# A change to a kernel

A Trainium2 kernel in raw Bass. Each change is traced through the code before it is run; then its result is given, and at the end why.

## The inputs

From the reference program:

~~~python
D_MODEL = 1024
BATCH = 1
SEQ = 512
DEPTH = 1
D_MIX = D_MODEL
D_LRU = D_MIX // 2
LRU_HEADS = 8
LRU_HEAD_DIM = D_LRU // LRU_HEADS
CONV_WIDTH = 4
LRU_C = 8.0
D_FOURIER = D_MIX - D_LRU
FOURIER_GROUPS = 4
FOURIER_GROUP_DIM = D_FOURIER // FOURIER_GROUPS
D_IN_PROJ = 2 * D_LRU + D_FOURIER
N_EXPERTS = 16
CAPACITY_FACTOR = 2
D_FF_EXPERT = 2 * D_MODEL
EPS = 1e-6
CHUNK = 64
LEFT_CHUNKS = 8
BAND_CHUNKS = LEFT_CHUNKS + 1
BAND = BAND_CHUNKS * CHUNK
N_HEADS = 8
HEAD_DIM = 64
ATTN_WIDTH = N_HEADS * HEAD_DIM
MAX_REL = 128
N_REL = CHUNK + MAX_REL
ATTN_SCALE = 1.0 / math.sqrt(HEAD_DIM)
NEG_INF = -1e30
SSM_WIDTH = 512
SSM_GROUP = 16
SSM_GROUPS = SSM_WIDTH // SSM_GROUP
SSM_STATE = 64
DT_MIN = 0.001
DT_MAX = 0.1
NORM_EPS = 1e-6
IN_COLS = 4 * ATTN_WIDTH + 2 * SSM_WIDTH + 2 * D_MODEL
SPLITS = list(np.cumsum([ATTN_WIDTH, ATTN_WIDTH, ATTN_WIDTH, ATTN_WIDTH, SSM_WIDTH, SSM_WIDTH, D_MODEL])[:])
_drawn_inputs = setup_inputs
def setup_inputs(seed=0):
    out = dict(first_inputs(seed))
    for name, value in second_inputs(seed + 1).items():
        if name != "x":
            out[name + "_2"] = value
    return out
def setup_inputs(seed=0):
    import zlib
    import numpy as np
    out = dict(_drawn_inputs(seed))
    spreads = {}
    factors = {'norm1_g': 3.136,
     'conv_b': 2.914,
     'lru_ba_f': 8.0,
     'lru_bx_f': 8.0,
     'lru_ba_b': 8.0,
     'lru_bx_b': 8.0,
     'norm2_g': 3.665,
     'normf_g': 2.712,
     'norm_gain_2': 8.0,
     'rel_bias_2': 8.0,
     'ssm_a_re_2': 64.0,
     'ssm_a_im_2': 64.0,
     'ssm_log_dt_2': 64.0,
     'ssm_b_re_2': 64.0,
     'ssm_b_im_2': 64.0,
     'ssm_c_re_2': 64.0,
     'ssm_c_im_2': 64.0,
     'b_glu_2': 53.947,
     'gate_bias_2': 40.359,
     'final_gain_2': 7.792}
    for name, (base, spread) in spreads.items():
        noise = np.random.default_rng([zlib.crc32(name.encode()), seed]).standard_normal(out[name].shape)
        drawn = base * np.exp(spread * noise) if base else spread * noise
        out[name] = __import__('jax').numpy.asarray(drawn.astype(out[name].dtype))
    for name, factor in factors.items():
        out[name] = (out[name] * factor).astype(out[name].dtype)
    return out
~~~

## The kernel

This version passes the check below. Parts that the changes do not touch are left out, as marked.

~~~python
from contextlib import ExitStack
import numpy as np
import concourse.bass as bass
from concourse import mybir
f32, f32r = mybir.dt.float32, mybir.dt.float32r
ALU = mybir.AluOpType
ACT = mybir.ActivationFunctionType
AX = mybir.AxisListType.X
P = 128
S = 512
D = 1024
TT = S // P
KT = D // P
LRU = D // 2
CT = LRU // P
# ... lines 16 to 18 left out
CAP = 2 * S // NE
# ... lines 20 to 34 left out
TWO_PI = 2 * np.pi
PI_HI = 6.28125
PI_MID = float(np.float32(np.round((TWO_PI - PI_HI) * 2 ** 20) / 2 ** 20))
PI_LO = float(np.float32(TWO_PI - PI_HI - PI_MID))
ROUND = 1.5 * 2 ** 23
SBUF = 53200
# ... lines 41 to 47 stand in the diff
EARLY = 3
MOE_END = B1_UNITS + NE * E_UNITS
COLS = [("g1", KT), ("g2", KT), ("gb2", KT), ("conv_w", CONV * CT), ("conv_b", CT),
        ("bias_lru", 4 * CT), ("lam", 2 * CT), ("b_glu", KT), ("gate_b", 2 * KT),
        ("a_re", GP), ("a_im", GP), ("log_dt", GP), ("skip", CT), ("rb_far", HEADS),
        ("w_router", KT * 2 * NE), ("g2w", KT)]
COL, NCOLS = {}, 0
for _name, _w in COLS:
# ... lines 56 to 61 stand in the diff
        self.uses, self.told, self.of, self.turn = [0] * 8, [0] * 8, {}, 0
    def add(self, name, bank=None, unit=None):
        if bank is None:
            bank = self.turn
            self.turn = (self.turn + 1) % 8
        if unit is None:
            self.told[bank] += 1
            end = (self.bank_full[bank], self.told[bank])
        else:
            end = (self.unit_used, unit + 1)
        self.of[name] = (bank, self.uses[bank], end)
        self.uses[bank] += 1
    def bank(self, name):
        return self.of[name][0]
# ... lines 76 to 79 left out
def build(nc, x, cols_d, cst_d, wbd_d, w_in, dft_s, w_out, w_gate, w_up, w_down, gf_d, w_in2, relp,
          bc_d, w_glu, w_ao, w_so, w_out2, gfin_d, out, u_dram, y_dram, x_dram):
    with ExitStack() as ctx:
        base = (nc.sbuf_base + 31) // 32 * 32
        ends = {}
        def area(name, off, *shape, parts=P, dtype=f32):
            n = int(np.prod(shape))
            assert off >= 0 and off + n <= SBUF, (name, off + n)
            ends[name] = off + -(-n // 8) * 8
            v = nc.alloc_sbuf_tensor_at(name, [P, n], dtype, offset=base + 4 * off)[0:parts, :]
            if len(shape) == 1:
                return v
            letters = "abcd"[:len(shape)]
            return v.rearrange(f"p ({' '.join(letters)}) -> p {' '.join(letters)}",
                               **dict(zip(letters[1:], shape[1:])))
        def area_r(name, off, *shape):
            return area(name, off, *shape, dtype=f32r)
        def flat(v):
            return v.rearrange("p a b -> p (a b)")
        ring = [area(f"ring{s}", s * UNIT, UNIT) for s in range(RING)]
        ring_r = [area_r(f"ring{s}_r", s * UNIT, UNIT) for s in range(RING)]
        wide = [area(f"wide{s}", s * WIDE, WIDE) for s in range(WIDE_RING)]
        xres = area("xres", RING * UNIT, TT, D)
        nrm = area("nrm", ends["xres"], TT, D)
        hT = area("hT", ends["nrm"], KT, S)
        hT_hi = area_r("hT_hi", ends["nrm"], KT, S)
        hT_lo = area_r("hT_lo", ends["xres"], KT, S)
# ... lines 107 to 112 left out
        Z = ends["kneg"]
        ident, dft, slotrow = cst[:, 0:P], cst[:, P:3 * P], cst[:, 3 * P:3 * P + CAP]
        group_of = cst[:, 3 * P + CAP:NCST]
        def col(name, i=0, n=1):
            return cols[:, COL[name] + i:COL[name] + i + n]
        mixT = area("mixT", Z, 2 * CT, S)
# ... lines 119 to 130 stand in the diff
        gsel = area("gsel", ends["sel"], TT, 2, CAP)
        gselT = area("gselT", ends["gsel"], TT, P)
        xinT = area("xinT", ends["gselT"], KT, CAP)
# ... lines 134 to 145 left out
        early = [area(f"early{i}", ends["eo"] + i * WIDE, WIDE) for i in range(EARLY - 1)]
        early.append(area(f"early{EARLY - 1}", ends["nrm"], WIDE))
        qT = area("qT", 0, CT, S)
        kT = area("kT", (RING2 + 3) * UNIT, CT, S)
# ... lines 150 to 186 left out
        za_lo, y_lo, ys_lo, ga_lo = (area_r(f"{n}_lo", ends[n] - w * S, w, S)
                                     for n, w in (("zaT", CT), ("qT", CT), ("kT", CT), ("gaT", KT)))
        assert ends["ga_hi"] <= ends["bbd"]
        yT = qT
        ysT = kT
        bank = [ctx.enter_context(nc.psum_tensor(f"bank{b}", [P, 512], f32)) for b in range(8)]
        def sem(name):
            return ctx.enter_context(nc.semaphore(name))
        ring_full = [sem(f"ring_full{s}") for s in range(RING)]
        wide_full = [sem(f"wide_full{s}") for s in range(WIDE_RING)]
        early_in = [sem(f"early_in{i}") for i in range(EARLY)]
        unit_used = sem("unit_used")
        w_hi, w_lo = sem("w_hi"), sem("w_lo")
        hi_ready, lo_ready = sem("hi_ready"), sem("lo_ready")
        x_saved, x_back = sem("x_saved"), sem("x_back")
        bank_full = [sem(f"bank_full{b}") for b in range(8)]
        bank_read = [sem(f"bank_read{b}") for b in range(8)]
        x_in = [sem(f"x_in{t}") for t in range(TT)]
        cols_in, cst_in, gf_in, rel_in = sem("cols_in"), sem("cst_in"), sem("gf_in"), sem("rel_in")
# ... lines 206 to 211 stand in the diff
            sem("conv_ready"), sem("acts_ready"), sem("m2_ready"), sem("root_ready"), sem("lru_done"))
        gelu_in, gelu_tanh, gt_free = sem("gelu_in"), sem("gelu_tanh"), sem("gt_free")
        soft_in, soft_exp, aff_ready, pos_ready = (
            sem("soft_in"), sem("soft_exp"), sem("aff_ready"), sem("pos_ready"))
        sel_ready, tanh_ready, act_ready = sem("sel_ready"), sem("tanh_ready"), sem("act_ready")
        u_out, u_in, y_out, y_in = sem("u_out"), sem("u_in"), sem("y_out"), sem("y_in")
        prep_in, prep_exp, prep_sin, sin_arg = (
            sem("prep_in"), sem("prep_exp"), sem("prep_sin"), sem("sin_arg"))
        wext_ready, wc_ready, pw_ready, states_ready = (
            sem("wext_ready"), sem("wc_ready"), sem("pw_ready"), sem("states_ready"))
        bbd_ready, ygelu_in, ytanh, y_ready = (
            sem("bbd_ready"), sem("ygelu_in"), sem("ytanh"), sem("y_ready"))
        max_ready, exp_ready, prob_ready = sem("max_ready"), sem("exp_ready"), sem("prob_ready")
        th_ready, glu_ready, merged = sem("th_ready"), sem("glu_ready"), sem("merged")
        between, final_ready, stored = sem("between"), sem("final_ready"), sem("stored")
        jobs = Jobs(bank_full, unit_used)
# ... lines 228 to 235 stand in the diff
            if what == "in":
                jobs.add(f"in{n}", unit=in_units[n // 2] if n % 2 else None)
            elif what == "four":
                for half in range(2):
                    jobs.add(f"four{n}_{half}")
# ... lines 241 to 250 stand in the diff
        jobs.add("logits", 1)
        jobs.add("scoreT", 2)
# ... lines 253 to 259 left out
        for k in range(KT):
            jobs.add(f"yT{k}", k)
        M = MOE_END
        for n in range(12):
            jobs.add(f"proj{n}", unit=M + n // 2 if n % 2 else None)
        for u in range(2):
            for t in range(TT):
                jobs.add(f"v{u}_{t}", unit=M + 6 + u if t == TT - 1 else None)
        GELU_STEP = 2 * CT + 2
        STEPS = 12
        for i in range(STEPS):
# ... lines 271 to 283 left out
            if i % 2 == 0 and i < 2 * CT:
                for name in ("st_re", "st_im"):
                    jobs.add(f"{name}_{i // 2}")
# ... lines 287 to 290 left out
        for u, (what, n0) in enumerate(last_units):
            for n in range(n0, n0 + 4):
                jobs.add(f"{what}{n}", unit=M + 20 + u if n == n0 + 3 else None)
        for o in range(8):
            jobs.add(f"fin{o}", unit=M + 29 if o == 7 else None)
        def full(eng, name):
            eng.wait_ge(*jobs.end(name))
        def was_read(eng, name):
            eng.wait_ge(bank_read[jobs.bank(name)], jobs.before(name) + 1)
        def read(name, ins):
            ins.then_inc(bank_read[jobs.bank(name)], 1)
        def slot_of(unit):
# ... lines 303 to 309 stand in the diff
        loads_e0 = [sum(moe_slot(n) == s for n in in_ring if n < E_UNITS) for s in range(WIDE_RING)]
        def loaded(eng, unit):
            s = slot_of(unit)
            if unit < MOE_END:
                n = unit // RING + 1
            else:
                n = loads_b1[s] + (unit - MOE_END) // RING2 + 1
# ... lines 317 to 333 stand in the diff
            if tile in jobs.of:
# ... lines 335 to 340 stand in the diff
            return view_r(hi_of(unit), inner), view_r(ring_r[slot_of(unit)], inner)
        block = ctx.enter_context(nc.Block())
        @block.sync
        def _(sp):
            def load(unit, src, inner):
                s = slot_of(unit)
                if unit >= MOE_END:
                    v = unit - MOE_END
                    last = last_of[s // 2] if v < RING2 else unit - RING2
                    sp.wait_ge(unit_used, last + 1)
                elif unit >= RING:
                    sp.wait_ge(unit_used, unit - RING + 1)
                sp.dma_start(view(unit, inner), src).then_inc(ring_full[s], 16)
            for t in range(TT):
                sp.dma_start(xres[:, t, :], x[t * P:(t + 1) * P, :]).then_inc(x_in[t], 16)
            w_in_k = w_in.rearrange("(k p) n -> p k n", p=P)
            for i, c in enumerate((0, 1, 4, 5, 2, 3)):
# ... lines 358 to 372 stand in the diff
                    src = w[bass.ds(e, 1), 2 * j * P:(2 * j + 2) * P, :].rearrange("a (p i) n -> p (a i n)", i=2)
                else:
                    j = m - KT
                    src = w_down[bass.ds(e, 1), 4 * j * P:(4 * j + 4) * P, :].rearrange("a (p i) n -> p (a i n)", i=4)
                sp.dma_start(dst, src).then_inc(arrived, 16)
            for n in range(2 * E_UNITS):
                e, m = n // E_UNITS, n % E_UNITS
                if WIDE_RING <= n < WIDE_RING + EARLY:
                    i = n - WIDE_RING
                    if i == 0:
                        sp.wait_ge(unit_used, B1_UNITS)
                    elif i == EARLY - 1:
                        sp.wait_ge(*jobs.end("logitT"))
                    load_expert(e, m, early[i], early_in[i])
# ... lines 387 to 393 stand in the diff
                    former = B1_UNITS + n - WIDE_RING
                sp.wait_ge(unit_used, former + 1)
                load_expert(e, m, wide[s], wide_full[s])
            with sp.Fori(2, NE) as e:
                for m in range(E_UNITS):
                    s = moe_slot(2 * E_UNITS + m)
                    sp.wait_ge(unit_used, e * E_UNITS + (B1_UNITS + m - WIDE_RING + 1))
# ... lines 401 to 403 left out
            for u, c in enumerate(order):
                load(MOE_END + u, w2[:, :, 256 * c:256 * c + 256], 256)
                if u == RING2 - 1:
                    for t in range(TT):
                        sp.wait_ge(between, t + 1)
                        sp.dma_start(x_dram[t * P:(t + 1) * P, :], xres[:, t, :]).then_inc(x_saved, 16)
            sp.wait_ge(x_saved, 16 * TT)
            sp.wait_ge(*jobs.end(f"pv{HEADS - 1}"))
            sp.dma_start(xres, x_dram.rearrange("(t p) n -> p t n", p=P)).then_inc(x_back, 16)
# ... lines 413 to 417 left out
            for t in range(TT):
                sp.wait_ge(final_ready, t + 1)
                sp.dma_start(out[t * P:(t + 1) * P, :], xres[:, t, :]).then_inc(stored, 16)
            sp.wait_ge(stored, 16 * TT)
        @block.tensor
        def _(pe):
            def start(name, **kw):
                b = jobs.bank(name)
                if jobs.before(name):
                    pe.wait_ge(bank_read[b], jobs.before(name))
                return bank[b]
            def finish(name, ins):
                who, _ = jobs.end(name)
                ins.then_inc(who, 1)
# ... lines 432 to 439 left out
            def split(unit):
                pe.wait_ge(w_lo, split_units.index(unit) + 1)
            def product(dst, a, b, first, last):
                pe.matmul(dst, a[0], b[1], start=first, stop=False)
                pe.matmul(dst, a[1], b[0], start=False, stop=False)
                return pe.matmul(dst, a[0], b[0], start=False, stop=last)
# ... lines 446 to 456 left out
            def out_project(prefix, rows, unit0, ms, rows_ready):
                for u, m0 in enumerate(ms):
                    unit = unit0 + u
                    for m in range(m0, m0 + 2):
                        both_stand(pe, rows_ready(m))
                    split(unit)
                    w = both(unit, D)
                    tail = u == len(ms) - 1
                    for o in range(8):
                        t, n = o // 2, o % 2
                        b = start(f"{prefix}{o}") if u == 0 else bank[jobs.bank(f"{prefix}{o}")]
                        for i in range(2):
                            last = product(b[:, :], [v[:, m0 + i, t * P:(t + 1) * P] for v in rows],
                                           [v[:, i, n * 512:n * 512 + 512] for v in w], u == 0 and i == 0, tail and i == 1)
                        if tail:
                            finish(f"{prefix}{o}", last)
                    if not tail:
                        last.then_inc(unit_used, 1)
            pe.wait_ge(cst_in, 16)
            transposes("xT", 0)
            for what, n in order_b1:
                if what == "in":
                    unit = in_units[n // 2]
                    if n % 2 == 0:
                        split(unit)
# ... lines 482 to 496 stand in the diff
                        wbd = view(W_LRU, P)
                    pe.wait_ge(conv_ready, n + 1)
                    for i in range(4):
                        b = start(f"lru{n}_{i}")
                        finish(f"lru{n}_{i}", pe.matmul(b[:, :], wbd[:, 4 * i + n, :], conv[:, n, :], start=True, stop=True))
# ... lines 502 to 522 stand in the diff
            wr = col("w_router", 0, KT * 2 * NE).rearrange("p (k e) -> p k e", k=KT)
            for k in range(KT):
                was_read(pe, f"h2T{k}")
# ... lines 526 to 528 left out
            finish("logitT", last)
            was_read(pe, "logitT")
            b = start("logits")
            finish("logits", pe.transpose(b[:, 0:P], logT, ident))
# ... lines 533 to 536 left out
            finish("scoreT", last)
# ... lines 538 to 542 left out
            def expert(e, first):
                def bank_free(b, n):
                    pe.wait_ge(bank_read[b], e * EU[b] + (moe_uses[b] + n))
                def arrived(m):
                    if first and WIDE_RING <= m < WIDE_RING + EARLY:
                        pe.wait_ge(early_in[m - WIDE_RING], 16)
                        return early[m - WIDE_RING]
                    s = moe_slot(m if first else E_UNITS + m)
                    if first:
                        pe.wait_ge(wide_full[s], 16 * (1 if m < WIDE_RING else loads_e0[s]))
                    else:
                        pe.wait_ge(wide_full[s], e * 32 + 16 * (loads_e0[s] - 2 + m // WIDE_RING + 1))
# ... lines 555 to 575 left out
                for m in range(KT):
# ... lines 577 to 583 left out
                    last.then_inc(unit_used, 1)
# ... lines 585 to 593 left out
                for j in range(4):
# ... lines 595 to 601 left out
                    last.then_inc(unit_used, 1)
# ... lines 603 to 723 left out
            for u, (what, n0) in enumerate(last_units):
                tile, rows = operands[what]
# ... lines 726 to 730 left out
        def _(act_e):
            steps = [0]
            def link(ins):
                steps[0] += 1
                ins.then_inc(act_step, 1)
                act_e.wait_ge(act_step, steps[0])
# ... lines 737 to 744 left out
            def scaled(prefix, gain):
                for k in range(KT):
                    full(act_e, f"{prefix}{k}")
                    read(f"{prefix}{k}", act_e.activation(hT[:, k, :], bank[k][:, :], ACT.Copy, scale=col(gain, k)))
            def scaled_hi(prefix, gain):
                for k in range(KT):
                    full(act_e, f"{prefix}{k}")
                    tile_hi(hT_hi[:, k, :], bank[k][:, :], scale=col(gain, k))
            def copy_out(name, dst, src=None):
                full(act_e, name)
# ... lines 755 to 772 stand in the diff
            act_e.wait_ge(cols_in, 16)
            weights_hi(0)
            scaled_hi("xT", "g1")
            weights_hi(1)
# ... lines 777 to 780 left out
            def project_out(n):
                copy_out(f"in{n}", lrux[:, n, CONV_LEFT:CONV_LEFT + S] if n < CT else mixT[:, n if n < 8 else n - 8, :])
            def gates(c):
                if c == 0:
                    act_e.wait_ge(k_ready, 1)
                for d in range(2):
                    tile = gt[:, d, :, :]
                    if c:
                        act_e.wait_ge(gt_free, c)
                    for j in range(2):
                        name = f"lru{c}_{2 * d + j}"
                        full(act_e, name)
                        read(name, act_e.activation(tile[:, j, :], bank[jobs.bank(name)][:, :], ACT.Tanh, scale=0.5,
                                                    bias=hbias[:, (2 * d + j) * CT + c:(2 * d + j) * CT + c + 1]))
                    was_read(act_e, f"lru{c}_{2 * d}")
# ... lines 796 to 798 left out
                                     bias=kneg[:, k:k + 1]).then_inc(acts_ready, 1)
            def roots_of(c):
# ... lines 801 to 809 stand in the diff
            project_out(0)
            project_out(1)
            weights_hi(2)
            project_out(2)
            gates(0)
            project_out(3)
            weights_hi(3)
            roots_of(0)
            project_out(4)
            gates(1)
            project_out(5)
            weights_hi(4)
# ... lines 822 to 836 stand in the diff
            weights_hi(8)
# ... lines 838 to 858 stand in the diff
                                 accum_out=stat[:, 8 + t:9 + t]).then_inc(square_sum, 1)
            scaled("h2T", "g2")
            copy_out("logitT", logT, bank[jobs.bank("logitT")][:, 0:P])
# ... lines 862 to 868 left out
            read("logits", last)
            copy_out("scoreT", score, bank[jobs.bank("scoreT")][0:NE, :])
            full(act_e, "posT")
            read("posT", act_e.activation(posT[:, :, 0:NE], bank[jobs.bank("posT")][:, 0:TT * NE].rearrange("p (t e) -> p t e", t=TT),
                                          ACT.Copy))
            with act_e.Fori(0, NE) as e:
# ... lines 875 to 877 left out
                act_e.activation(xg, bank[0][:, :], ACT.Copy).then_inc(bank_read[0], 1)
                filled(7, 0)
                act_e.activation(flat(gselT), bank[7][:, :], ACT.Copy).then_inc(bank_read[7], 1)
                act_e.wait_ge(unit_used, e * E_UNITS + (B1_UNITS + KT - 1))
                for b in range(2):
                    act_e.activation(th[:, b, :], bank[1 + b][:, :], ACT.Tanh, scale=0.5).then_inc(tanh_ready, 1)
                for b in range(2):
                    filled(5 + b, 0)
                    act_e.activation(actT[:, 4 * b:4 * b + 4, :].rearrange("p a b -> p (a b)"), bank[5 + b][:, :],
                                     ACT.Copy).then_inc(bank_read[5 + b], 1)
                act_e.wait_ge(unit_used, e * E_UNITS + (B1_UNITS + E_UNITS))
                act_e.activation(eo, bank[7][:, :], ACT.Copy).then_inc(bank_read[7], 1)
            weights_hi(M)
            weights_hi(M + 1)
            for t in range(TT):
                act_e.wait_ge(bank_read[(7, 2, 4, 6)[t]], jobs.before(f"yT{(7, 2, 4, 6)[t]}"))
# ... lines 894 to 999 left out
        def _(pool):
            steps = [0]
            def link(ins):
                steps[0] += 1
                ins.then_inc(pool_step, 1)
                pool.wait_ge(pool_step, steps[0])
# ... lines 1006 to 1022 left out
            pool.wait_ge(unit_used, B1_UNITS + WIDE_RING + EARLY)
# ... lines 1024 to 1080 left out
            pool.dma_start(yT, y_dram.rearrange("(c p) t j -> p c (t j)", p=P)).then_inc(y_in, 16)
            full(pool, f"pv{HEADS - 1}")
# ... lines 1083 to 1085 left out
        def _(dve):
            steps = [0]
            def link(ins):
                steps[0] += 1
                ins.then_inc(dve_step, 1)
                dve.wait_ge(dve_step, steps[0])
            def tt(out_, a, b, op):
                return dve.tensor_tensor(out_, a, b, op)
            def stt(out_, a, s, b, op0, op1):
                return dve.scalar_tensor_tensor(out_, a, s, b, op0, op1)
            def normalise(n0, count0):
                for t in range(TT):
                    dve.wait_ge(root_mean, count0 + t + 1)
                    dve.tensor_scalar(nrm[:, t, :], xres[:, t, :], stat[:, n0 + 4 + t:n0 + 5 + t], None,
# ... lines 1100 to 1106 stand in the diff
            def scaled_lo(prefix, gain):
                for k in range(KT):
                    if k >= 3 * KT // 4:
                        full(dve, f"{prefix}{KT - 1}")
                    high_stands(dve, f"{prefix}{k}")
                    read(f"{prefix}{k}", stt(hT_lo[:, k, :], bank[k][:, :], col(gain, k), hT_hi[:, k, :], ALU.mult,
                                             ALU.subtract))
# ... lines 1114 to 1119 left out
            weights_lo(0)
            scaled_lo("xT", "g1")
            weights_lo(1)
            dve.wait_ge(lam_ln, 1)
            link(dve.tensor_scalar(kpos, col("lam", 0, 2 * CT), 0.0, None, ALU.min))
            link(tt(kpos, kpos, kneg, ALU.subtract))
            link(dve.tensor_scalar(kpos, kpos, LRU_C / 2, None, ALU.mult))
            dve.tensor_scalar(kneg, kpos, -1.0, None, ALU.mult).then_inc(k_ready, 1)
            def convolved(c):
                was_read(dve, f"in{c}")
                o = conv[:, c, :]
                link(dve.tensor_scalar(o, lrux[:, c, 0:S], col("conv_w", c), col("conv_b", c), ALU.mult, ALU.add))
                for k in range(1, CONV):
                    last = stt(o, lrux[:, c, k:k + S], col("conv_w", k * CT + c), o, ALU.mult, ALU.add)
# ... lines 1134 to 1140 stand in the diff
                    stt(gt[:, d, 3, :], gt[:, d, 0, :], 1.0, gt[:, d, 3, :], ALU.add, ALU.mult).then_inc(m2_ready, 1)
# ... lines 1142 to 1147 stand in the diff
                    a, b, h = gt[:, d, 2, :], gt[:, d, 1, :], gt[:, d, 0, :]
                    if d:
# ... lines 1150 to 1159 stand in the diff
                stt(mixT[:, c, :], mixT[:, c, :], 0.5, conv[:, c, :], ALU.mult, ALU.mult).then_inc(lru_done, 1)
            convolved(0)
# ... lines 1162 to 1199 stand in the diff
                    r = xres[:, o // 2, o % 2 * 512:o % 2 * 512 + 512]
                    full(dve, name)
                    read(name, stt(r, bank[jobs.bank(name)][:, :], scale, r, ALU.mult, ALU.add))
            residual("out", 1.0)
            normalise(8, TT)
            full(dve, "logits")
            b = bank[jobs.bank("logits")]
# ... lines 1207 to 1213 stand in the diff
            for t in range(TT):
                if t < TT - 1:
                    dve.wait_ge(soft_exp, t + 1)
                else:
                    was_read(dve, "logits")
# ... lines 1219 to 1223 left out
            was_read(dve, "scoreT")
            for _ in range(CAP // 8):
# ... lines 1226 to 1241 left out
            with dve.Fori(0, NE) as e:
# ... lines 1243 to 1252 left out
                dve.wait_ge(unit_used, e * E_UNITS + (B1_UNITS + KT))
# ... lines 1254 to 1282 left out
            dve.memset(flat(prep), 0.0).then_inc(prep_in, 1)
# ... lines 1284 to 1339 left out
            while n < NCH:
                ec = p(9).unsqueeze(2).to_broadcast([P, GP, n])
                es = p(6).unsqueeze(2).to_broadcast([P, GP, n])
                lo, hi = slice(0, n), slice(n, 2 * n)
# ... lines 1344 to 1412 left out
            def gelu_end(c):
                dve.wait_ge(ytanh, c + 1)
                stt(yT[:, c, :], tmp[:, c % 2, :], 1.0, yT[:, c, :], ALU.add, ALU.mult).then_inc(y_ready, 1)
# ... lines 1416 to 1532 left out
def lay_out(i):
# ... lines 1534 to 1543 left out
    parts = {
        "g1": tiles(f["norm1_g"]), "g2": tiles(f["norm2_g"]), "gb2": tiles(f["norm_gain_2"][0]),
        "conv_w": tiles(f["conv_w"].reshape(-1)), "conv_b": tiles(f["conv_b"]),
        "bias_lru": np.concatenate([tiles(f[n]) for n in ("lru_ba_f", "lru_bx_f", "lru_ba_b", "lru_bx_b")], 1),
        "lam": np.concatenate([tiles(f["lru_lam_f"]), tiles(f["lru_lam_b"])], 1),
        "b_glu": tiles(f["b_glu_2"][0]), "gate_b": tiles(f["gate_bias_2"][0]),
        "a_re": pairs(f["ssm_a_re_2"][0])[:, :, 0], "a_im": pairs(f["ssm_a_im_2"][0])[:, :, 0],
        "log_dt": pairs(np.repeat(f["ssm_log_dt_2"][0][:, None], NS, 1))[:, :, 0],
        "skip": tiles(f["ssm_d_2"][0]),
        "rb_far": np.repeat(f["rel_bias_2"][0][:, NREL - 1][None], P, 0),
        "g2w": f["norm2_g"].reshape(KT // 2, P, 2).transpose(1, 0, 2).reshape(P, KT),
        "w_router": np.pad(f["w_router"].reshape(KT, P, NE).transpose(1, 0, 2), ((0, 0), (0, 0), (0, NE))).reshape(P, -1),
    }
    cols = np.concatenate([parts[n] for n, _ in COLS], 1)
    c_re, c_im = (f[n][0].transpose(0, 2, 1) for n in ("ssm_c_re_2", "ssm_c_im_2"))
    bc = np.stack([pairs(f["ssm_b_re_2"][0]), pairs(f["ssm_b_im_2"][0]), pairs(c_re), pairs(c_im)], 1)
    n = np.arange(P)
    ang = 2 * np.pi * (np.outer(n, n) % P) / P
    cst = np.concatenate([np.eye(P), np.cos(ang), np.sin(ang), np.tile(np.arange(CAP), (P, 1)),
# ... lines 1563 to 1569 stand in the diff
        "gf": f["normf_g"], "w_in2": f["w_in_2"][0],
        "relp": np.pad(f["rel_bias_2"][0], ((0, 0), (CHUNK, REL + P - CHUNK - NREL)), mode="edge"),
        "bc": bc.reshape(P, -1), "w_glu": f["w_glu_2"][0], "w_ao": f["w_attn_out_2"][0],
        "w_so": f["w_ssm_out_2"][0], "w_out2": f["w_out_2"][0], "gfin": f["final_gain_2"],
    }
def kernel(**inputs):
# ... lines 1576 to 1579 left out
    for name, a in lay_out(inputs).items():
        a = np.ascontiguousarray(a)
        arrays[f"in_{name}"] = a
        args.append(nc.dram_tensor(f"in_{name}", a.shape, mybir.dt.from_np(a.dtype), kind="ExternalInput").ap())
    args.append(nc.dram_tensor("out", (S, D), f32, kind="ExternalOutput").ap())
    args.append(nc.dram_tensor("u_scratch", (LRU, T8, NCH), f32, kind="Internal").ap())
    args.append(nc.dram_tensor("y_scratch", (LRU, T8, NCH), f32, kind="Internal").ap())
    args.append(nc.dram_tensor("x_scratch", (S, D), f32, kind="Internal").ap())
# ... lines 1588 to 1590 left out
~~~

## The check

Each version is built for the chip and then run in the instruction-level simulator with its race detector on. The run must end, and the outputs must be finite and agree with the reference within bounds. A version can fail by a data race, a semaphore race, a deadlock, NaN or inf, wrong values, a read of memory that it has not written, or a refusal by the build. The simulator fills memory that was never written with NaN and refuses most reads of bytes that still belong to an earlier tile. The race detector takes semaphore waits and drains, with what follows from them, as order. Queue order serves between TensorE's matmuls and transposes, except in the row-tile case below; on another engine it does not order a compute instruction's write after an earlier compute instruction's read, whatever the distance. It also counts as data races, when nothing orders them, two engines on one PSUM bank and 32-partition quadrant, reads included; two matmuls from different row tiles of one tiling mode into one bank and quadrant; and two Pool instructions in which different Q7 cores both read or both write the same 16 partitions, the cores being counted from each operand's start partition. A wait on an engine's compute instruction covers its earlier compute instructions. Most reads of SBUF or PSUM bytes last written under another tensor's name are refused, padding included.

## Change 1, to the kernel above

~~~diff
--- before.py
+++ after.py
@@ -41,7 +41,7 @@
 UNIT = 2048
 RING = 12
 RING2 = 3
-B1_UNITS = 13
+B1_UNITS = 12
 WIDE = 2 * UNIT
 E_UNITS = 12
 WIDE_RING = RING // 2
@@ -56,6 +56,10 @@
     COL[_name] = NCOLS
     NCOLS += _w
 NCST = 3 * P + CAP + CG
+HALF = S // 2
+HB = HALF + 1
+HW = HALF + 2
+NDFT = 5 * HW
 class Jobs:
     def __init__(self, bank_full, unit_used):
         self.bank_full, self.unit_used = bank_full, unit_used
@@ -119,12 +123,16 @@
         lrux = area("lrux", ends["mixT"], CT, S + CONV)
         conv = area("conv", ends["lrux"], CT, S)
         gt = area("gt", ends["conv"], 2, 4, S)
-        hi_b1 = [area_r(f"hi{i}", ends["conv"] + i * UNIT, UNIT) for i in range(2)]
+        hi_b1 = ring_r[4:6] + [area_r(f"hi{i}", ends["conv"] + i * UNIT, UNIT) for i in range(2)]
         mix_hi = hT_hi
         mix_lo = area_r("mix_lo", Z, 2 * CT, S)
-        hi_dft = [area_r("hi_cos", ends["gt"], UNIT), ring_r[4]]
-        four_hi = area_r("four_hi", 0, TT, CT, 2 * P)
-        four_lo = area_r("four_lo", ends["four_hi"], TT, CT, 2 * P)
+        hi_dft = area_r("hi_dft", ends["gt"], NDFT)
+        fold = area("fold", ends["hi_dft"], CT, HALF)
+        sin_part = area("sin_part", ends["hi_dft"], CT, HB)
+        four_hi = area_r("four_hi", 0, 2, 2, CT, P)
+        four_lo = area_r("four_lo", ends["four_hi"], 2, 2, CT, P)
+        mid_hi = area_r("mid_hi", ends["four_lo"], CT, P)
+        mid_lo = area_r("mid_lo", ends["mid_hi"], CT, P)
         aff = area("aff", Z, TT, NE + 1)
         posT = area("posT", ends["aff"], TT, NE + 1)
         sel = area("sel", ends["posT"], TT, CAP)
@@ -206,6 +214,7 @@
         bc_in, gfin_in = sem("bc_in"), sem("gfin_in")
         dve_step, act_step, pool_step = sem("dve_step"), sem("act_step"), sem("pool_step")
         square_sum, root_mean, normed = sem("square_sum"), sem("root_mean"), sem("normed")
+        folded = sem("folded")
         pad_zero, halves, lam_ln, k_ready = (
             sem("pad_zero"), sem("halves"), sem("lam_ln"), sem("k_ready"))
         conv_ready, acts_ready, m2_ready, root_ready, lru_done = (
@@ -228,8 +237,8 @@
         for k in range(KT):
             jobs.add(f"xT{k}", k)
         order_b1 = [("in", 0), ("in", 1), ("in", 2), ("lru", 0), ("in", 3), ("in", 4), ("lru", 1), ("in", 5), ("in", 6),
-                    ("in", 7)] + [("four", c) for c in range(CT)] + [
-            ("lru", 2), ("in", 8), ("in", 9), ("in", 10), ("lru", 3), ("in", 11)] + [("mix", g) for g in range(CT)]
+                    ("in", 7), ("in", 8)] + [("four", c) for c in range(2)] + [("mid", 0)] + [
+            ("lru", 2), ("in", 9), ("in", 10), ("lru", 3), ("in", 11)] + [("mix", g) for g in range(CT)]
         W_LRU = 5
         in_units = (0, 1, 2, 3, 4, 6)
         for what, n in order_b1:
@@ -241,10 +250,13 @@
             elif what == "lru":
                 for i in range(4):
                     jobs.add(f"lru{n}_{i}", unit=W_LRU if (n, i) == (CT - 1, 3) else None)
+            elif what == "mid":
+                jobs.add("mid")
             else:
-                jobs.add(f"mix{n}", unit=8 if n == CT - 1 else None)
+                jobs.add(f"sin{n}")
+                jobs.add(f"cos{n}", unit=7 if n == CT - 1 else None)
         for o in range(8):
-            jobs.add(f"out{o}", unit=12 if o == 7 else None)
+            jobs.add(f"out{o}", unit=B1_UNITS - 1 if o == 7 else None)
         for k in range(KT):
             jobs.add(f"h2T{k}", k)
         jobs.add("logitT", 0)
@@ -303,7 +315,7 @@
             return unit % RING if unit < MOE_END else 1 + (unit - MOE_END) % RING2
         def moe_slot(n):
             assert n < WIDE_RING or n >= WIDE_RING + EARLY
-            return (1 + (n if n < WIDE_RING else n - EARLY)) % WIDE_RING
+            return (0, 1, 3, 2, 4, 5)[(n if n < WIDE_RING else n - EARLY) % WIDE_RING]
         in_ring = [n for n in range(NE * E_UNITS) if n < WIDE_RING or n >= WIDE_RING + EARLY]
         last_of = {moe_slot(n): B1_UNITS + n for n in in_ring}
         loads_b1 = [sum(u % RING == s for u in range(B1_UNITS)) for s in range(RING)]
@@ -317,17 +329,18 @@
             eng.wait_ge(ring_full[s], 16 * n)
         def view(unit, inner):
             return ring[slot_of(unit)].rearrange("p (k n) -> p k n", n=inner)
-        split_units = [*in_units, *range(7, 13), *range(M, M + 30)]
-        split_tiles = [f"{n}{k}" for n, w in (("xT", KT), ("four", CT), ("mix", CT), ("lru", CT), ("yT", KT), ("za", CT), ("y", CT),
+        split_units = [*in_units, *range(7, B1_UNITS), *range(M, M + 30)]
+        split_tiles = [f"{n}{k}" for n, w in (("xT", KT), ("four", 2), ("mix", CT), ("lru", CT), ("yT", KT), ("za", CT), ("y", CT),
                                               ("ys", CT), ("ga", KT)) for k in range(w)]
         split_tiles = [h for t in split_tiles for h in ([t + "_0", t + "_1"] if t[:4] == "four" else [t])]
+        split_tiles.insert(split_tiles.index("mix0"), "mid")
         in_sbuf = [t for t in split_tiles if t not in jobs.of]
         def hi_of(unit):
             if unit >= M:
                 return hi_b2[(unit - M) % 2]
             if unit in in_units:
                 return ring_r[RING - 2 + in_units.index(unit) % 2]
-            return hi_dft[unit - 7] if unit < 9 else hi_b1[(unit - 9) % 2]
+            return hi_dft if unit == 7 else hi_b1[unit - 8]
         def high_stands(eng, tile):
             eng.wait_ge(hi_ready, split_tiles.index(tile) + 1)
         def both_stand(eng, tile):
@@ -335,6 +348,8 @@
                 was_read(eng, tile)
             else:
                 eng.wait_ge(lo_ready, in_sbuf.index(tile) + 1)
+        def used(unit, v):
+            return v[:, 0:NDFT] if unit == 7 else v
         def view_r(v, inner):
             return v.rearrange("p (k n) -> p k n", n=inner)
         def both(unit, inner):
@@ -358,15 +373,13 @@
                 load(in_units[i], w_in_k[:, :, 256 * c:256 * c + 256], 256)
                 if i == 1:
                     load(W_LRU, wbd_d.rearrange("p (k n) -> p k n", n=P), P)
-            for i in range(2):
-                load(7 + i, dft_s[i].rearrange("(k p) n -> p k n", p=P), S)
+            sp.dma_start(ring[7][:, 0:NDFT], dft_s).then_inc(ring_full[7], 16)
             w_out_m = w_out.rearrange("(m p) n -> p m n", p=P)
             for u, m in enumerate((4, 6, 0, 2)):
-                if u in (1, 2):
-                    sp.wait_ge(unit_used, in_units[3 + u] + 1)
-                if u == 3:
-                    sp.wait_ge(unit_used, 9)
-                load(9 + u, w_out_m[:, m:m + 2, :], D)
+                if u >= 2:
+                    sp.wait_ge(unit_used, in_units[2 + u] + 1)
+                load(8 + u, w_out_m[:, m:m + 2, :], D)
+            sp.wait_ge(unit_used, 8)
             def load_expert(e, m, dst, arrived):
                 if m < KT:
                     w, j = (w_gate, w_up)[m % 2], m // 2
@@ -387,7 +400,7 @@
                     continue
                 s = moe_slot(n)
                 if n < WIDE_RING:
-                    former = 2 * s + 1 if s else B1_UNITS - 1
+                    former = (7, 7, 9, 7, 9, B1_UNITS - 1)[s]
                 elif n < 2 * WIDE_RING + EARLY:
                     former = B1_UNITS + n - WIDE_RING - EARLY
                 else:
@@ -482,15 +495,20 @@
                     project(f"in{n}", both(unit, 256), (n % 2) * P, (hT_hi, hT_lo), KT, None if n else "xT")
                 elif what == "four":
                     if n == 0:
+                        pe.wait_ge(folded, 2)
+                    for part in range(2):
+                        b = start(f"four{n}_{part}")
+                        rows = (fold, mixT[:, CT:2 * CT, 0:HALF])[part]
                         for g in range(CT):
-                            was_read(pe, f"in{4 + g}")
-                    for half in range(2):
-                        b = start(f"four{n}_{half}")
-                        for i in range(2):
-                            g = 2 * half + i
-                            last = pe.matmul(b[:, 256 * i:256 * i + 256], mixT[:, CT + g, n * P:(n + 1) * P], dft,
-                                             start=True, stop=True)
-                        finish(f"four{n}_{half}", last)
+                            last = pe.matmul(b[:, g * P:(g + 1) * P], rows[:, g, n * P:(n + 1) * P],
+                                             dft[:, part * P:(part + 1) * P], start=True, stop=True)
+                        finish(f"four{n}_{part}", last)
+                elif what == "mid":
+                    b = start("mid")
+                    for g in range(CT):
+                        last = pe.matmul(b[0:1, g * P:(g + 1) * P], mixT[:, CT + g, HALF:HB], dft[:, 0:P],
+                                         start=True, stop=True)
+                    finish("mid", last)
                 elif what == "lru":
                     if n == 0:
                         loaded(pe, W_LRU)
@@ -502,21 +520,23 @@
                 else:
                     if n == 0:
                         split(7)
-                        for c in range(CT):
-                            for half in range(2):
-                                both_stand(pe, f"four{c}_{half}")
-                    b = start(f"mix{n}")
-                    for i in range(2):
-                        if i == 1 and n == 0:
-                            split(8)
-                        w = both(7 + i, S)
-                        for t in range(TT):
-                            last = product(b[:, :], [v[:, t, n, i * P:(i + 1) * P] for v in (four_hi, four_lo)],
-                                           [v[:, t, :] for v in w], i == 0 and t == 0, i == 1 and t == TT - 1)
-                        if i == 0 and n == CT - 1:
-                            last.then_inc(unit_used, 1)
-                    finish(f"mix{n}", last)
-            out_project("out", (mix_hi, mix_lo), 9, (4, 6, 0, 2),
+                        for c in range(2):
+                            for part in range(2):
+                                both_stand(pe, f"four{c}_{part}")
+                        both_stand(pe, "mid")
+                    w = [v[:, 0:NDFT].rearrange("p (k n) -> p k n", n=HW) for v in (hi_dft, ring_r[7])]
+                    b = start(f"sin{n}")
+                    for t in range(2):
+                        last = product(b[:, 0:HW], [v[:, t, 1, n, :] for v in (four_hi, four_lo)],
+                                       [v[:, 2 + t, :] for v in w], t == 0, t == 1)
+                    finish(f"sin{n}", last)
+                    b = start(f"cos{n}")
+                    for t in range(2):
+                        product(b[:, 0:HW], [v[:, t, 0, n, :] for v in (four_hi, four_lo)],
+                                [v[:, t, :] for v in w], t == 0, False)
+                    finish(f"cos{n}", product(b[:, 0:HW], [v[0:1, n, :] for v in (mid_hi, mid_lo)],
+                                              [v[0:1, 4, :] for v in w], False, True))
+            out_project("out", (mix_hi, mix_lo), 8, (4, 6, 0, 2),
                         lambda m: f"mix{m - CT}" if m >= CT else f"lru{m}")
             transposes("h2T", TT)
             b = start("logitT")
@@ -755,18 +775,16 @@
                 read(name, act_e.activation(dst, bank[jobs.bank(name)][:, :] if src is None else src, ACT.Copy))
             def weights_hi(unit):
                 loaded(act_e, unit)
-                if unit == 9:
+                if unit in (8, 9):
+                    act_e.wait_ge(unit_used, unit - 3)
+                elif unit == 10:
                     act_e.wait_ge(gt_free, CT)
-                elif unit == 8:
-                    act_e.wait_ge(unit_used, 5)
                 elif unit in in_units[2:]:
                     act_e.wait_ge(unit_used, in_units[in_units.index(unit) - 2] + 1)
                 elif unit in (M, M + 1):
                     s = RING2 + 1 + unit - M
                     act_e.wait_ge(unit_used, last_of[s // 2] + 1)
-                elif unit > 1 and unit not in (7, 10):
-                    act_e.wait_ge(unit_used, unit - 1)
-                act_e.activation(hi_of(unit), ring[slot_of(unit)], ACT.Copy).then_inc(w_hi, 1)
+                act_e.activation(hi_of(unit), used(unit, ring[slot_of(unit)]), ACT.Copy).then_inc(w_hi, 1)
             def tile_hi(dst, src, **kw):
                 act_e.activation(dst, src, ACT.Copy, **kw).then_inc(hi_ready, 1)
             squares(0, lambda t: act_e.wait_ge(x_in[t], 16))
@@ -801,9 +819,11 @@
                 for d in range(2):
                     act_e.wait_ge(m2_ready, 2 * c + d + 1)
                     act_e.activation(gt[:, d, 3, :], gt[:, d, 3, :], ACT.Sqrt).then_inc(root_ready, 1)
+            def sine_out(g):
+                copy_out(f"sin{g}", sin_part[:, g, :], bank[jobs.bank(f"sin{g}")][:, 0:HB])
             def mix_out(g):
-                full(act_e, f"mix{g}")
-                tile_hi(mix_hi[:, CT + g, :], bank[jobs.bank(f"mix{g}")][:, :])
+                was_read(act_e, f"cos{g}")
+                tile_hi(mix_hi[:, CT + g, :], mixT[:, CT + g, :])
             def gelu_tanhs(c):
                 act_e.wait_ge(gelu_in, c + 1)
                 act_e.activation(lrux[:, c, 0:S], lrux[:, c, 0:S], ACT.Tanh, scale=GELU_C).then_inc(gelu_tanh, 1)
@@ -822,15 +842,16 @@
             roots_of(1)
             project_out(6)
             project_out(7)
-            for c in range(CT):
-                for half in range(2):
-                    name = f"four{c}_{half}"
+            project_out(8)
+            for c in range(2):
+                for part in range(2):
+                    name = f"four{c}_{part}"
                     full(act_e, name)
-                    tile_hi(four_hi[:, c, 2 * half:2 * half + 2, :].rearrange("p a b -> p (a b)"),
-                            bank[jobs.bank(name)][:, :])
+                    tile_hi(flat(four_hi[:, c, part, :, :]), bank[jobs.bank(name)][:, :])
+            full(act_e, "mid")
+            tile_hi(flat(mid_hi[0:1, :, :]), bank[jobs.bank("mid")][0:1, :])
             weights_hi(6)
             gates(2)
-            project_out(8)
             roots_of(2)
             project_out(9)
             weights_hi(7)
@@ -838,21 +859,21 @@
             project_out(10)
             gates(3)
             project_out(11)
+            sine_out(0)
+            sine_out(1)
             roots_of(3)
-            mix_out(0)
-            for c in range(CT - 1):
+            sine_out(2)
+            sine_out(3)
+            for g in range(CT):
+                mix_out(g)
+            weights_hi(9)
+            for c in range(CT):
                 gelu_tanhs(c)
-            mix_out(1)
-            gelu_tanhs(CT - 1)
-            weights_hi(9)
-            mix_out(2)
-            mix_out(3)
             weights_hi(10)
             for c in range(CT):
                 act_e.wait_ge(lru_done, c + 1)
                 tile_hi(mix_hi[:, c, :], mixT[:, c, :])
             weights_hi(11)
-            weights_hi(12)
             for t in range(TT):
                 was_read(act_e, f"out{2 * t + 1}")
                 act_e.activation(nrm[:, t, :], xres[:, t, :], ACT.Square,
@@ -1100,7 +1121,8 @@
                                       ALU.mult).then_inc(normed, 1)
             def weights_lo(unit):
                 dve.wait_ge(w_hi, split_units.index(unit) + 1)
-                tt(ring_r[slot_of(unit)], ring[slot_of(unit)], hi_of(unit), ALU.subtract).then_inc(w_lo, 1)
+                tt(used(unit, ring_r[slot_of(unit)]), used(unit, ring[slot_of(unit)]), hi_of(unit),
+                   ALU.subtract).then_inc(w_lo, 1)
             def tile_lo(tile, dst, src, hi):
                 high_stands(dve, tile)
                 tt(dst, src, hi, ALU.subtract).then_inc(lo_ready, 1)
@@ -1134,7 +1156,7 @@
                     if k < CONV - 1:
                         link(last)
                 last.then_inc(conv_ready, 1)
-            def recurrences(c):
+            def recurrence_inputs(c):
                 for d in range(2):
                     dve.wait_ge(acts_ready, 2 * c + d + 1)
                     link(tt(gt[:, d, 0, :], gt[:, d, 2, :], gt[:, d, 2, :], ALU.mult))
@@ -1142,6 +1164,7 @@
                 for d in range(2):
                     last = stt(gt[:, d, 1, :], gt[:, d, 1, :], 1.0, conv[:, c, :], ALU.add, ALU.mult)
                 link(last)
+            def recurrence_scans(c):
                 for d in range(2):
                     dve.wait_ge(root_ready, 2 * c + d + 1)
                     link(stt(gt[:, d, 1, :], gt[:, d, 3, :], 0.5, gt[:, d, 1, :], ALU.mult, ALU.mult))
@@ -1150,10 +1173,22 @@
                         a, b, h = a[:, ::-1], b[:, ::-1], h[:, ::-1]
                     link(dve.tensor_tensor_scan(h, a, b, 0.0, ALU.mult, ALU.add))
                 tt(conv[:, c, :], gt[:, 0, 0, :], gt[:, 1, 0, :], ALU.add).then_inc(gt_free, 1)
+            def folds():
+                for g in range(CT):
+                    was_read(dve, f"in{CT + g}")
+                f = mixT[:, CT:2 * CT, :]
+                dve.tensor_copy(fold[:, :, 0:1], f[:, :, 0:1])
+                link(tt(fold[:, :, 1:HALF], f[:, :, 1:HALF], f[:, :, S - 1:HALF:-1], ALU.add))
+                dve.memset(f[:, :, 0:1], 0.0).then_inc(folded, 1)
+                tt(f[:, :, 1:HALF], f[:, :, 1:HALF], f[:, :, S - 1:HALF:-1], ALU.subtract).then_inc(folded, 1)
+            def unfold(g):
+                was_read(dve, f"sin{g}")
+                full(dve, f"cos{g}")
+                y, b = mixT[:, CT + g, :], bank[jobs.bank(f"cos{g}")]
+                tt(y[:, 0:HB], b[:, 0:HB], sin_part[:, g, :], ALU.subtract)
+                read(f"cos{g}", tt(y[:, S - 1:HALF:-1], b[:, 1:HALF], sin_part[:, g, 1:HALF], ALU.add))
             def mix_low(g):
-                high_stands(dve, f"mix{g}")
-                read(f"mix{g}", tt(mix_lo[:, CT + g, :], bank[jobs.bank(f"mix{g}")][:, :], mix_hi[:, CT + g, :],
-                                   ALU.subtract))
+                tile_lo(f"mix{g}", mix_lo[:, CT + g, :], mixT[:, CT + g, :], mix_hi[:, CT + g, :])
             def gated_lru(c):
                 dve.wait_ge(gelu_tanh, c + 1)
                 link(stt(mixT[:, c, :], lrux[:, c, 0:S], 1.0, mixT[:, c, :], ALU.add, ALU.mult))
@@ -1162,38 +1197,42 @@
             convolved(1)
             weights_lo(2)
             convolved(2)
-            recurrences(0)
+            recurrence_inputs(0)
             weights_lo(3)
+            recurrence_scans(0)
             convolved(3)
-            recurrences(1)
+            recurrence_inputs(1)
             weights_lo(4)
-            for c in range(CT):
-                for half in range(2):
-                    name = f"four{c}_{half}"
-                    g = slice(2 * half, 2 * half + 2)
+            recurrence_scans(1)
+            folds()
+            for c in range(2):
+                for part in range(2):
+                    name = f"four{c}_{part}"
                     high_stands(dve, name)
-                    read(name, tt(four_lo[:, c, g, :].rearrange("p a b -> p (a b)"), bank[jobs.bank(name)][:, :],
-                                  four_hi[:, c, g, :].rearrange("p a b -> p (a b)"), ALU.subtract))
+                    read(name, tt(flat(four_lo[:, c, part, :, :]), bank[jobs.bank(name)][:, :],
+                                  flat(four_hi[:, c, part, :, :]), ALU.subtract))
+            high_stands(dve, "mid")
+            read("mid", tt(flat(mid_lo[0:1, :, :]), bank[jobs.bank("mid")][0:1, :], flat(mid_hi[0:1, :, :]), ALU.subtract))
             weights_lo(6)
-            recurrences(2)
+            recurrence_inputs(2)
+            recurrence_scans(2)
             weights_lo(7)
             weights_lo(8)
-            recurrences(3)
-            dve.wait_ge(gt_free, CT)
+            recurrence_inputs(3)
+            for g in range(CT):
+                unfold(g)
             mix_low(0)
             mix_low(1)
+            recurrence_scans(3)
+            mix_low(2)
+            mix_low(3)
             weights_lo(9)
-            gated_lru(0)
-            gated_lru(1)
-            mix_low(2)
-            gated_lru(2)
-            gated_lru(3)
-            mix_low(3)
+            for c in range(CT):
+                gated_lru(c)
             weights_lo(10)
             for c in range(CT):
                 tile_lo(f"lru{c}", mix_lo[:, c, :], mixT[:, c, :], mix_hi[:, c, :])
             weights_lo(11)
-            weights_lo(12)
             def residual(prefix, scale):
                 for o in range(8):
                     name = f"{prefix}{o}"
@@ -1207,7 +1246,7 @@
             for t in range(TT):
                 last = dve.tensor_reduce(stat[:, 16 + t:17 + t], b[:, 32 * t:32 * t + NE], AX, ALU.max, negate=True)
             last.then_inc(soft_in, 1)
-            full(dve, f"mix{CT - 1}")
+            full(dve, f"cos{CT - 1}")
             dve.memset(aff[:, :, NE:NE + 1], 0.0)
             dve.memset(posT[:, :, NE:NE + 1], -1.0)
             dve.memset(ones, 1.0)
@@ -1563,7 +1602,13 @@
                           np.arange(P)[:, None] // SG == np.arange(CG)[None]], 1).astype(np.float32)
     n = np.arange(S)
     ang = 2 * np.pi * (np.outer(n, n) % S) / S
-    dft_s = (np.stack([np.cos(ang), -np.sin(ang)]) / np.sqrt(S * P)).astype(np.float32)
+    cos, sin = ((w(ang) / np.sqrt(S * P)).astype(np.float32) for w in (np.cos, np.sin))
+    dft_s = np.zeros((P, 5, HW), np.float32)
+    for t in range(2):
+        dft_s[:, t, 0:HB], dft_s[:, 2 + t, 0:HB] = cos[t * P:(t + 1) * P, 0:HB], sin[t * P:(t + 1) * P, 0:HB]
+    dft_s[:, 2:4, HALF] = 0.0
+    dft_s[0, 4, 0:HB] = cos[HALF, 0:HB]
+    dft_s = dft_s.reshape(P, NDFT)
     return {
         "x": f["x"][0], "cols": cols, "cst": cst, "wbd": bd.reshape(P, -1), "w_in": f["w_in"], "dft_s": dft_s,
         "w_out": f["w_out"], "w_gate": f["w_gate"], "w_up": f["w_up"], "w_down": f["w_down"],
~~~

### Trace

1. Hunks in order.
- Constants: B1_UNITS is 12; HALF 256, HB 257, HW 258 and NDFT 1290 are new.
- Areas: hi_b1 has four entries; hi_dft, fold, sin_part, the four tiles and mid tiles change. Semaphore `folded` is new.
- Jobs: two four steps, mid, sin/cos in place of mix; unit 7 ends at cos3.
- moe_slot is permuted; split_units, split_tiles, hi_of and used change.
- SP: direct load of unit 7, w_out as units 8 to 11, new `former`.
- PE: four, mid, sin, cos, out from unit 8.
- ACT: `weights_hi` waits rewritten, sine_out, mix_out, new order.
- DVE: used, split recurrences, folds, unfold, mix_low, new order. Host: dft_s.

2. Space. Visible sizes: ring 24576, xres, nrm and hT 12288, cols about 416, cst 456, small stat tiles; then mixT 4096, lrux 2064, conv 2048, gt 4096, hi_dft 1296, fold or sin_part 1028. With about 120 words of small tiles this is near 52,330 of 53,200. The exact total needs the left-out lines 107-112; nothing printed exceeds the limit.

3. Do the unit counts agree with PE order? in9 gives unit_used 5, lru3_3 gives 6, in11 gives 7, cos3 gives 8, then 9, 10, 11, and out7 gives 12. `full(cos3)` is unit_used >= 8. w_hi and w_lo both run 0,1,2,3,4,6,7,8,9,10,11, which matches split_units. hi_ready runs xT, four0_0 to four1_1, mid, mix0 to mix3, lru, matching split_tiles. lo_ready runs mix0 to mix3, then lru, matching in_sbuf.

4. Banks by turn: in8 0, four 1 to 4, mid 5, lru2 6,7,0,1, in9 2, in10 3, lru3 4 to 7, in11 0, sin0 1, cos0 2, up to cos3 0, out0 1 to out7 0. Every `start` waits for the earlier reader. There are now 49 rotating jobs instead of 48, so later ones shift one bank; their visible waits go through jobs.bank.

5. Folding. `folds` waits for in4 to in7. The linked add follows the copy of column 0, so the memset of that column comes after its reader. 511:256:-1 has 255 elements, as has 1:256. The in-place subtraction reads only its own index and the upper half. PE waits `folded` >= 2, both increments. The middle element 256 stays untouched for `mid`. This closes.

6. Arithmetic. C is even and the sine sum S is odd in the output index, so y[k] = C-S and y[512-k] = C+S. `unfold` writes 0..256 by subtraction and 511..257 by addition. Row 4, partition 0 of dft_s carries cos(256k). Column 257 is zero, so HW=258 reads written data. The cosine group opens only at t == 0 and closes with the three one-row products. The values agree.

7. Does sin_part overwrite fold too early, or get read under the wrong name? ACT writes it after `full(sin0)`, which follows every fold read on PE, and MATMULs complete in program order. DVE reads it as sin_part after `was_read(sin{g})`, and only columns 0..256. The order stands.

8. mixT: `unfold` follows full(cos), behind all four and mid reads. `mix_out` waits for the second DVE read of cos; `mix_low` waits high_stands before overwriting the same bytes as mix_lo. DVE's own read after write is covered by that round trip. One PSUM input per DVE instruction is legal by the Trainium skill's PSUM page.

9. First-layer high buffers. Unit 8 uses ring 4 after unit_used >= 5, unit 9 ring 5 after >= 6. Units 10 and 11 use gt's two halves (ends["conv"] is gt's start), after gt_free 4. The w_out loads into rings 10 and 11 wait 5 and 7, past units 4 and 6. These close.

10. Expert slots: the first six loads go to wide 0,1,3,2,4,5. Slots 0 and 1 hold four and mid tiles until unit_used 8; slot 2 holds the high parts of units 8 and 9 until 10; slot 3 frees at 8, 4 at 10, 5 at 12. The tuple (7,7,9,7,9,11) plus one gives those values. Loads n=9,10,11 reuse slots 0,1,3, and loads_e0 is 2 there, 1 elsewhere; `arrived` follows.

11. What left with the waits in `weights_hi`? The deleted branch is `elif unit > 1 and unit not in (7, 10): act_e.wait_ge(unit_used, unit - 1)`. It served units 11 and 12, and also every unit from M+2 up, since only M and M+1 match their own branch. The new chain has no branch for M+2 to M+29. But `hi_of` still returns `hi_b2[(unit - M) % 2]` for them, so unit u writes the buffer PE reads for unit u-2.

12. Does `loaded` cover it? For v >= RING2 the load waits last = unit - 3, hence unit_used >= unit - 2, which proves unit-3 finished, not unit-2. For M+2 it waits only on last_of of an expert slot. For v >= RING2 one unit is missing each time.

13. Could an ACT copy supply the order? For early projections a `full(proj...)` might; lines 894-999 are left out. Take fin, which ends at M+29 and, with eight output tiles and 1024 rows in pairs, spans M+26 to M+29. If it uses the same accumulation as `out_project`, a non-tail unit only does `last.then_inc(unit_used, 1)`; no bank finishes before the tail. Then M+26's end shows only as unit_used M+27. weights_hi(M+28) overwrites M+26's high part, and its load proves only M+26, meaning unit M+25. w_hi and w_lo run from ACT to DVE to PE, giving ACT nothing back. A separate explicit wait could exist only in unseen lines.

14. Can a hang come first? PE's waits on w_lo, lo_ready and banks all have earlier producers; ACT's sin copies precede roots_of(3), while DVE unfolds before recurrence_scans(3), with no cycle found.

15. The folding appears sound throughout. The ranked fault is the lost guard on reuse of the two second-layer high buffers: an ACT write unordered with PE's reads of unit u-2. Wrong values would be a possible consequence, but the race detector should report the missing order first. A data race is forecast.

Verdict before the run: it fails with a data race (chance of passing: 10 in 100).

### Result

The version failed with a data race.

~~~text
RaceCondition: Single-core race (core 0)
WRITE(ring4_r_65) without proper synchronization with prior op READ(ring4_r_65) which is PE instruction #4208, but this WRITE is only synchronized with PE instructions through #4205.
Prior Instruction I-3293 :  PE Matmult out=[dt.float32@bank5_set:[[512, 128], [1, 512]]] in=[dt.float32r@za_hi_155_set:[[2048, 128], [1, 512]], dt.float32r@ring4_r_65_set:[[2048, 128], [1, 128]]] start_tensor_calc=False stop_tensor_calc=False tile_size=(128, 128) tile_position=(0, 0) 
Current Instruction I-4459 : ACT Activation wait:S[ring_full2]>=144 out=[dt.float32r@ring4_r_65_set:[[2048, 128], [1, 2048]]] in=[dt.float32@ring2_51_set:[[2048, 128], [1, 2048]], 0, 1, 0] func=ActivationFunctionType.Copy  update:S[w_hi]++1
~~~

## Trying a fix

Step 11 found it. On ACT's line, `ring_full2` >= 144 is nine loads of slot 2: 1 + 22 // 3 + 1, hence unit M+22. It writes ring4_r; PE's #4208 reads it for likely unit M+20, and ACT is ordered only through #4205. Needed: `unit_used` >= unit - 1.

~~~diff
--- before.py
+++ after.py
@@ -785,4 +785,6 @@
                     s = RING2 + 1 + unit - M
                     act_e.wait_ge(unit_used, last_of[s // 2] + 1)
+                elif unit > M + 1:
+                    act_e.wait_ge(unit_used, unit - 1)
                 act_e.activation(hi_of(unit), used(unit, ring[slot_of(unit)]), ACT.Copy).then_inc(w_hi, 1)
             def tile_hi(dst, src, **kw):
~~~

For every unit from M+2 on, a count of unit - 1 proves that unit - 2, the last reader of the same `hi_b2` buffer, has finished. The kernel before the change had this very wait in the same place of the second layer, so a new deadlock is unlikely. First-layer units keep their new branches, and no space or job count moves. What remains is a second fault late in the run, or wrong values, that the race hid. Chance of passing: 89 in 100.

The patched version passed the check.

The run confirms that the restored wait clears the reported race and brings up no second fault under the check; the patched version was not run on a chip. It cures the fault: `hi_b2` holds two buffers, so the reuse needs exactly this order. Nothing of the folding is given up. Which unit the matmult belongs to is inferred, because the second layer's PE lines are left out; the try says likely.

## Why change 1 failed

The rule comes from the code: `hi_of` returns `hi_b2[(unit - M) % 2]`, so a unit may overwrite its buffer only after PE has finished the unit two before. The deleted branch `elif unit > 1 and unit not in (7, 10)` protected this reuse in the passing kernel.

A chip would be exposed too: the Trainium skill's architecture page calls the engines independent processors, synchronised only through semaphores, and unsynchronised access to one memory a real hazard. Weights overwritten before PE reads them give wrong products. Not run on a chip.

The trace in hindsight. The forecast was right. Steps 11 and 12 decided it. Step 2 is false: "near 52,330"; its own terms with `hi_dft`, 1028 and 120 more words give 52,484, still under 53,200. Step 14 is false in saying that the sin copies precede `roots_of(3)`: `sine_out(2)` and `sine_out(3)` come after it. There is still no cycle through it, because `roots_of(3)` waits only for `m2_ready`, which `recurrence_inputs(3)` raises before DVE unfolds. Step 13 used M+28 against M+26 and rested on left-out lines. The message shows that unseen ACT waits did not cover one such reuse, M+22 against likely M+20; it says nothing of the fin pair. The patched version, with no other edit, shows that folding, expert slots and space hold under the check.

To carry over. When a catch-all wait branch is rewritten because early unit numbers moved, list every later unit that also fell into it, and compare its buffer's reuse distance (two units here) with what the remaining load wait proves (three units back).
